# A change to a kernel

A Trainium2 kernel in Tile. Each change is traced through the code before it is run; then its result is given, and at the end why.

## The inputs

From the reference program:

~~~python
D_MODEL = 1024
BATCH = 1
SEQ = 1024
DEPTH = 1
GRID_W = 64
CTX_LEN = 256
S5_WIDTH = 512
S5_GROUP_CH = 16
S5_GROUPS = S5_WIDTH // S5_GROUP_CH
S5_STATE = 64
DT_MIN = 1e-3
DT_MAX = 1e-1
CONV_WIDTH = 512
CONV_K = 3
N_EXPERT_GROUPS = 4
EXPERTS_PER_GROUP = 8
N_EXPERTS = N_EXPERT_GROUPS * EXPERTS_PER_GROUP
EXPERT_FF = 512
TOP_K_IN_GROUP = 2
EXPERT_BLOCK = 128
IN_PROJ_WIDTH = S5_WIDTH + 3 * CONV_WIDTH + 2 * D_MODEL
ALPHA = (2.0 * DEPTH) ** 0.25
BETA = (8.0 * DEPTH) ** -0.25
LN_EPS = 1e-6
POS_BASE = 10000.0
kernel_name = 'hybrid_s5_shortconv_hmoe_prefix_block'
~~~

The reference program's inputs, by name, type and shape:

~~~text
x: float32 [1, 1024, 1024]
c: float32 [1, 1024]
ctx: float32 [1, 256, 1024]
c_ctx: float32 [1024]
w_ada: float32 [1, 1024, 6144]
b_ada: float32 [1, 6144]
w_in: float32 [1, 1024, 4096]
s5_log_dt_f: float32 [1, 32]
s5_a_re_f: float32 [1, 32, 64]
s5_a_im_f: float32 [1, 32, 64]
s5_b_re_f: float32 [1, 32, 64, 16]
s5_b_im_f: float32 [1, 32, 64, 16]
s5_c_re_f: float32 [1, 32, 16, 64]
s5_c_im_f: float32 [1, 32, 16, 64]
s5_log_dt_b: float32 [1, 32]
s5_a_re_b: float32 [1, 32, 64]
s5_a_im_b: float32 [1, 32, 64]
s5_b_re_b: float32 [1, 32, 64, 16]
s5_b_im_b: float32 [1, 32, 64, 16]
s5_c_re_b: float32 [1, 32, 16, 64]
s5_c_im_b: float32 [1, 32, 16, 64]
s5_d: float32 [1, 32, 16]
s5_w_glu_val: float32 [1, 512, 1024]
s5_w_glu_gate: float32 [1, 512, 1024]
conv_w: float32 [1, 3, 512]
conv_w_out: float32 [1, 512, 1024]
w_o: float32 [1, 1024, 1024]
ln1_g: float32 [1, 1024]
ln1_b: float32 [1, 1024]
router_w_group: float32 [1, 1024, 4]
router_b_group: float32 [1, 4]
router_w_expert: float32 [1, 1024, 32]
router_b_expert: float32 [1, 32]
exp_w_gate: float32 [1, 32, 1024, 512]
exp_w_up: float32 [1, 32, 1024, 512]
exp_w_down: float32 [1, 32, 512, 1024]
ln2_g: float32 [1, 1024]
ln2_b: float32 [1, 1024]
~~~

## The kernel

This version passes the check below. Parts that the changes do not touch are left out, as marked.

~~~python
import math
from itertools import count
from contextlib import ExitStack
import concourse.bass as bass
import concourse.tile as tile
from concourse import mybir
from concourse.masks import make_identity
from concourse._compat import with_exitstack
F32 = mybir.dt.float32
F32R = mybir.dt.float32r
BF16 = mybir.dt.bfloat16
I32 = mybir.dt.int32
AF = mybir.ActivationFunctionType
ALU = mybir.AluOpType
AX = mybir.AxisListType
PSUM = bass.MemoryType.PSUM
DRAM = bass.MemoryType.DRAM
P = 128
T = 1024
D = 1024
NT = T // P
NK = D // P
NE = 32
FF = 512
NPAIR = 16
CH = 8
NJ = T // CH
NJC = 32
ALPHA = 2.0 ** 0.25
EPS = 1e-6
# ... lines 31 to 36 stand in the diff
LN2_HI = 0.693359375
LN2_LO = -2.12194440054690e-4
INV2PI = 0.15915494309189535
C1 = 6.28125
C2 = 0.001934051513671875
C3 = 1.2556659146089e-06
@with_exitstack
def block_kernel(ctx: ExitStack, tc: tile.TileContext, I, out):
    nc = tc.nc
    V, S, G, PE = nc.vector, nc.scalar, nc.gpsimd, nc.tensor
    def pool(stack, name, bufs=1, **kw):
        return stack.enter_context(tc.tile_pool(name=name, bufs=bufs, reuse_waits="tile", **kw))
    const = pool(ctx, "const")
    scratch = pool(ctx, "scratch", space=DRAM)
    ld = nc.sync.dma_start
    def dram(name, shape, dtype=F32):
        return scratch.tile(shape, dtype, tag=name, name=name)
    def sb(pl, name, shape, dtype=F32, **kw):
        return pl.tile(shape, dtype, tag=kw.pop("tag", name), name=name, **kw)
    xs_d = dram("xs_d", [NT, P, D])
    x1_d = dram("x1_d", [NT, P, D])
    h2_d = dram("h2_d", [T, D])
    y_d = dram("y_d", [2 * T, D])
    sig_d = dram("sig_d", [16, P, T])
    w_d = [dram(f"w_d{q}", [2, 8, P, 384]) for q in range(4)]
# ... lines 62 to 65 left out
    ident = sb(const, "ident", [P, P])
    make_identity(nc, ident)
# ... lines 68 to 75 left out
    S.activation(sc, sc, AF.Silu)
    def split(hi, lo, src, eng=None):
        S.activation(hi, src, AF.Copy)
        (eng or V).tensor_tensor(lo, src, hi.bitcast(F32), op=ALU.subtract)
    def mm3(ps, a, b, first, last):
        PE.matmul(ps, a[0], b[0], start=first, stop=False)
        PE.matmul(ps, a[0], b[1], start=False, stop=False)
        PE.matmul(ps, a[1], b[0], start=False, stop=last)
    def warm(ps, us):
        for _ in range(round(us / 0.425)):
            PE.matmul(ps[:, 0:256], ident, ident.unsqueeze(1).to_broadcast([P, 2, P]), start=True, stop=True)
    def ln_stats(pl, src):
        st = sb(pl, "st", [P, 2, 6])
        V.bn_stats(st[:, 0, :], src[:, 0:512])
        V.bn_stats(st[:, 1, :], src[:, 512:1024])
        mv = sb(pl, "mv", [P, 2])
        V.bn_aggr(mv, st)
        ve = sb(pl, "ve", [P, 1])
        V.tensor_scalar(ve, mv[:, 1:2], EPS, None, op0=ALU.add)
        rs = sb(pl, "rs", [P, 1])
# ... lines 96 to 117 left out
    def prep_small(sp, sa, sbm):
# ... lines 119 to 122 left out
        dt, th, kk, mag, sn, cs, t1, t2 = (t(n) for n in ("dt", "th", "kk", "mag", "sn", "cs", "t1", "t2"))
        ki = sb(sp, "ki", sh, I32, bufs=1)
# ... lines 125 to 152 left out
        V.tensor_scalar(kk, th, INV2PI, MAGIC, op0=ALU.mult, op1=ALU.add)
        yield
        V.tensor_scalar(kk, kk, MAGIC, None, op0=ALU.subtract)
# ... lines 156 to 159 left out
        V.tensor_scalar(th, th, 0.5, None, op0=ALU.mult)
# ... lines 161 to 165 left out
        V.tensor_scalar(cs, t2, 1.0 / math.factorial(12), None, op0=ALU.mult)
        yield
        for n in range(5, 0, -1):
            sg = -1.0 if n % 2 else 1.0
            V.scalar_tensor_tensor(sn, sn, sg / math.factorial(2 * n + 1), t2, op0=ALU.add, op1=ALU.mult)
            yield
            V.scalar_tensor_tensor(cs, cs, sg / math.factorial(2 * n), t2, op0=ALU.add, op1=ALU.mult)
            yield
        V.scalar_tensor_tensor(t1, sn, 1.0, th, op0=ALU.add, op1=ALU.mult)
        yield
        V.tensor_scalar(cs, cs, 1.0, None, op0=ALU.add)
        yield
        V.scalar_tensor_tensor(sn, t1, 2.0, cs, op0=ALU.mult, op1=ALU.mult)
# ... lines 179 to 181 left out
        V.tensor_scalar(cs, t2, -2.0, 1.0, op0=ALU.mult, op1=ALU.add)
# ... lines 183 to 186 left out
        V.tensor_mul(abr, mag, cs)
# ... lines 188 to 255 left out
    RW, XT, XN, MR = {}, {}, {}, {}
    SEQ = [0, 1, 2, ("c", 0), ("c", 1), 3, 4, 5, 6, 7]
    def load_x(x):
        if x < len(SEQ):
            k = SEQ[x]
            XT[x] = sb(lp, "xt", [P, D], bufs=4)
            ld(XT[x], I["x"][k] if type(k) is int else I["ctx"][k[1]])
# ... lines 263 to 273 left out
    def ada_pe(g):
        w = RW.pop(("g", g))
        pr = sb(ps1, "pu", [P, 512], bufs=2)
        for k in range(NK):
            PE.matmul(pr[0:2, 0:256], sc[:, k, :], w[:, :, k, :], start=(k == 0), stop=(k == NK - 1))
        ROW[g] = sb(rawp, "row", [2, 256], bufs=3)
        S.activation(ROW[g], pr[0:2, 0:256], AF.Copy)
        if g:
            ada_tp(g - 1)
    def ada_tp(g):
        for z in range(2):
            PE.transpose(mt_ps[:, 2 * g + z, :], ROW[g][:, z * P:(z + 1) * P], ident[0:2, 0:2])
# ... lines 286 to 296 left out
    def ada_sum(d):
        for v in range(2):
            PE.matmul(mt_ps[:, 2 * GN + d, v:v + 1], ACC[d][:, v], ones, start=True, stop=True)
    ACC = []
    PP = {}
    def pos_pe(x):
        if x < len(SEQ) and type(SEQ[x]) is int:
            PP[x] = sb(ps1, "pp", [P, 512], bufs=2)
            PE.matmul(PP[x], sel[:, SEQ[x], :], cemb, start=True, stop=True)
    def pos_pool(x):
        if x < len(SEQ) and type(SEQ[x]) is int:
            G.tensor_tensor(XT[x][:, 0:512], XT[x][:, 0:512], posr, op=ALU.add)
    def ln_a(x):
        if x >= len(SEQ):
            return
        xt = XT[x]
        if x in PP:
            V.tensor_add(xt[:, 512:1024], xt[:, 512:1024], PP.pop(x))
            ld(xs_d[SEQ[x]], xt)
        MR[x] = ln_stats(lp, xt)
# ... lines 317 to 321 left out
    TP = {}
    def ln_p(x):
        if x < len(SEQ):
            xn = XN.pop(x)
            for q in range(2):
                TP[x, q] = sb(ps1, "tp", [P, 4, P], bufs=3)
                if q == 0 and x in (0, 2, 5):
                    warm(TP[x, q].rearrange("p a b -> p (a b)"), (0.85, 0, 2.1, 0, 0, 1.3)[x])
                for z in range(4):
                    PE.transpose(TP[x, q][:, z, :], xn[:, (4 * q + z) * P:(4 * q + z + 1) * P], ident)
    def ln_m(x):
        if x < len(SEQ):
            which = 0 if type(SEQ[x]) is int else 1
            for q in range(2):
                pt = TP.pop((x, q))
                TM[x, q] = sb(lp, "tm", [P, 4, P], bufs=3)
                for z in range(4):
                    c = 4 * q + z
                    S.activation(TM[x, q][:, z, :], pt[:, z, :], AF.Identity,
# ... lines 341 to 344 left out
    def ln_h(x, q, eng):
# ... lines 346 to 348 left out
        off = k * P if type(k) is int else CO + k[1] * P
        tm = TM.pop((x, q))
        a, b = hh[:, 4 * q:4 * q + 4, off:off + P], hl[:, 4 * q:4 * q + 4, off:off + P]
# ... lines 352 to 355 left out
    def split_u(i, eng):
        split(wuh[:, 2 * i:2 * i + 2], wul[:, 2 * i:2 * i + 2], RW.pop(("u", i)), eng)
    def gemm_x(i, mid=None):
# ... lines 359 to 361 left out
        for k in range(NK):
            if mid and k == 4:
                mid()
            mm3(pu, (hh[:, k, i * P:(i + 1) * P], hl[:, k, i * P:(i + 1) * P]), (wuh[:, k, :], wul[:, k, :]), k == 0, k == NK - 1)
        S.activation(uj[:, :, i, :], pu.rearrange("p (g c) -> p g c", c=16), AF.Copy)
    UT, UC = {}, {}
    def ctx_gemm(m):
        pu = sb(ps1, "pu", [P, 512], bufs=2)
        for k in range(NK):
            mm3(pu[:, 0:256], (wuh[:, k, m * P:(m + 1) * P], wul[:, k, m * P:(m + 1) * P]),
                (hh[:, k, CO:T], hl[:, k, CO:T]), k == 0, k == NK - 1)
        UT[m] = sb(lp, "ut", [P, 256])
        S.activation(UT[m], pu[:, 0:256], AF.Copy)
    def ctx_t1(m):
        UC[m] = ucj[m % 2]
        for q in range(2):
            pt = sb(ps1, "tp", [P, 4, P], bufs=3)
            for z in range(4):
                s_ = 4 * q + z
                PE.transpose(pt[0:NJC, z, :], UT[m][:, s_ * NJC:(s_ + 1) * NJC], ident)
            V.tensor_copy(UC[m][:, :, 4 * q:4 * q + 4, :].rearrange("p g s c -> p s g c"),
                          pt[0:NJC].rearrange("p s (g c) -> p s g c", c=16))
    def ctx_t2(m):
        pt = sb(ps1, "tp", [P, 512], bufs=3)
        for z in range(8):
            PE.transpose(pt[:, z * NJC:(z + 1) * NJC], UC[m][:, z].rearrange("p s c -> p (s c)"), ident[0:NJC, 0:NJC])
        split(uch[:, 8 * m:8 * m + 8], ucl[:, 8 * m:8 * m + 8], pt[:, 0:256].rearrange("p (a b) -> p a b", a=8))
# ... lines 389 to 398 left out
    def split_unit(i, eng=G):
        if i < len(UNITS):
            WS[i] = sb(wq, "wh", [P, NK, P], F32R), sb(wq, "wl", [P, NK, P], F32R)
            split(*WS[i], UW.pop(i), eng)
    CO = T - 2 * P
    small = prep_small(lp, sa, sbm)
# ... lines 405 to 407 left out
    def run(g):
        for _ in g:
            pass
    def weave2(*gens):
        live = list(gens)
        while live:
            for g in list(live):
                if next(g, live) is live:
# ... lines 416 to 437 left out
    def take(g, n):
        for _ in range(n):
            if next(g, MARK) is MARK:
# ... lines 441 to 446 left out
    weave2(chain(ada_dve(0), ada_dve(1)), take(small, 32))
    ln_a(0)
    ada_pe(3)
    weave2(ada_dve(2), take(small, 20))
# ... lines 451 to 475 left out
    hh = sb(hp, "hh", [P, NK, T], F32R)
    hl = sb(hp, "hl", [P, NK, T], F32R)
# ... lines 478 to 491 left out
    for x, k in enumerate(SEQ):
        load_x(x + 5)
        if x:
            ln_t(x + 1)
            if type(k) is int:
# ... lines 497 to 503 left out
        for _ in take(small, (12, 0, 1, 1, 1, 1, 1, 2, 40, 0)[x]):
# ... lines 505 to 523 left out
    def half_mm(i, n):
        pg = sb(psg, f"g{n}", [P, 512])
        wh, wl = WS[i]
        for k in range(NK):
            mm3(pg, (wh[:, k, :], wl[:, k, :]), (hh[:, k, n * 512:(n + 1) * 512], hl[:, k, n * 512:(n + 1) * 512]),
# ... lines 529 to 533 left out
    def post(i, n, pg):
        kind, m = UNITS[i]
        c = slice(n * 512, (n + 1) * 512)
        if kind == "m":
            sg = sb(sgp, "sg", [P, 512])
            S.activation(sg, pg, AF.Sigmoid)
            later(sig_d[m, :, c], sg)
        elif kind == "z":
            if n == 0:
                CV[m] = [sb(*((cvp, "z"), (cvp, "z"), (s5c, "uch"), (s5c, "ucl"))[m], [P, T])]
            S.activation(CV[m][0][:, c], pg, AF.Copy)
        elif kind == "c":
            v = CV[m][0]
            V.tensor_mul(v[:, c], pg, v[:, c])
            if n:
# ... lines 549 to 551 left out
                S.activation(ac, v, AF.Copy, scale=w1)
# ... lines 553 to 559 left out
        else:
            vb = sb(sgp, "sg", [P, 512])
# ... lines 562 to 565 left out
    def later(dst, src):
        DF.append((dst, src))
    def flush():
        for dst, src in DF:
            ld(dst, src)
        DF.clear()
    def half(before=(), after=()):
# ... lines 573 to 595 left out
    QN = 4
    full = [P, QN, CH, 16]
# ... lines 598 to 601 left out
    def cmul(eng, n, q, tab, d, lo, a, b, c_, d_, op_re, op_im):
        sl = slice(QN * q, QN * q + QN)
        def pw(r):
            return tab[:, d, r, sl, lo:lo + CH].unsqueeze(3).to_broadcast(full)
        def mt(ap):
            return ap[:, sl].unsqueeze(2).to_broadcast(full)
        re, im = (sb(sp, f"c{n}{z}", full, bufs=2 - n) for z in "ri")
        x, y = (sb(sp, f"c{z}", full) for z in "xy")
# ... lines 610 to 616 left out
    def prep_v(q, d):
# ... lines 618 to 622 left out
        for r in range(2):
            pt = sb(pst, "t", [P, 4, P])
            for z in range(4):
                PE.transpose(pt[:, z, :], vv[r][:, z].rearrange("p a b -> p (a b)"), ident)
            split(svh[:, :, r], svl[:, :, r], pt.rearrange("p z (g n) -> p (z g) n", g=2))
# ... lines 628 to 630 left out
    def prep_r(q):
# ... lines 632 to 639 left out
        rr = []
        for d in range(2):
# ... lines 642 to 645 left out
            rr.append(cmul(V, d, q, tab, d, lo, cr, ci, ni, cr, ALU.subtract, ALU.subtract))
        yield
        for d in range(2):
            if d == 0:
                k0 = sb(pst, "t", [P, 512])[0:32, 0:QN * 16].rearrange("p (a b) -> p a b", a=QN)
                for z in range(QN):
                    for n, (d_, r) in enumerate(((0, 0), (0, 1), (1, 0), (1, 1))):
                        PE.matmul(k0[:, z, :], bpd[d_][:, r, z, :], (scm[:, d_] if r == 0 else ncim[:, d_])[:, QN * q + z, :],
# ... lines 654 to 656 left out
            for z in range(4):
                for r in range(2):
                    PE.matmul(pk[0:32, z, :], bpd[d][:, r, z, :],
                              rr[d][r][:, z].rearrange("p a b -> p (a b)"), start=(r == 0), stop=(r == 1))
            dst = kk[:, :, 9:17, :] if d == 0 else kk[:, :, 0:8, :]
            S.activation(dst, pk[0:32].rearrange("p a (t c) -> p a t c", t=CH), AF.Copy)
            rh, rl = (sb(sk, f"r{x}{d}", [P, QN, 2, P], F32R) for x in "hl")
            for r in range(2):
                split(rh[:, :, r], rl[:, :, r], rr[d][r].rearrange("p q a b -> p q (a b)"))
# ... lines 666 to 669 left out
        kh, kl = (sb(sk, f"k{x}", [32, QN, 272], F32R) for x in "hl")
        split(kh, kl, kk.rearrange("p q t c -> p q (t c)"))
# ... lines 672 to 679 left out
    def ada_to(raw, pl):
        AR["raw"], AR["pl"] = raw, pl
    BR = {}
    def ada_rest(q):
# ... lines 684 to 686 left out
        if q % 2 == 0:
            BR[q // 2] = [sb(AR["pl"], "br", [1, 2 * P])]
            ld(BR[q // 2][0], I["b_ada"][0:1, 2048 + q * P:2048 + (q + 2) * P])
        whole = q < 8
        if not whole:
            acc = sb(AR["pl"], "acc", [P, P])
# ... lines 693 to 696 left out
        if q % 2 == 0:
            BR[q // 2].append(sb(AR["pl"], "mr", [1, 2 * P]))
        br, mr = BR[q // 2]
        pb = sb(pst, "t", [P, 512])
        if whole:
            for k in range(NK):
                PE.matmul(pb[0:1, 0:P], sc[:, k, 0:1], w[:, k, :], start=(k == 0), stop=(k == NK - 1))
        else:
            PE.matmul(pb[0:1, 0:P], ones, acc, start=True, stop=True)
# ... lines 706 to 711 left out
    def ada_start():
        g_ = next(aq, None)
        if g_ is not None:
# ... lines 715 to 727 left out
    before, after = [[] for _ in range(HP + 8)], [[] for _ in range(HP + 8)]
# ... lines 729 to 761 left out
    def in_a(pr, pt):
        for h in range(2):
            g = 2 * pr + h
            PE.transpose(pt[:, h * P:(h + 1) * P], uj[:, g].rearrange("p s c -> p (s c)"), ident)
        uh, ul = sb(s5w, "uh", [P, 2, P], F32R), sb(s5w, "ul", [P, 2, P], F32R)
        split(uh, ul, pt[:, 0:256].rearrange("p (a b) -> p a b", a=2))
        UP[pr] = uh, ul
    def in_b(pr):
# ... lines 770 to 775 left out
        for h in range(2):
            pv = sb(pst, "t", [P, 512])
            mm3(pv[:, 0:384], (uh[:, h, :], ul[:, h, :]), (wh[:, h, :], wl[:, h, :]), True, True)
            pvs.append(pv)
        pc = sb(pst, "t", [P, 512])
        for h in range(2):
            g = 2 * pr + h
            mm3(pc[0:NJC, h * 256:(h + 1) * 256], (uch[:, g, :], ucl[:, g, :]), (wh[:, h, 0:256], wl[:, h, 0:256]), True, True)
        for h in range(2):
            S.activation(vj[:, :, h, :], pvs[h][:, 0:256].rearrange("p (a b) -> p a b", a=4), AF.Copy)
            V.tensor_copy(uj[:, 2 * pr + h].rearrange("p s c -> p (s c)"), pvs[h][:, 256:384])
        V.tensor_copy(vjc, pc[0:NJC].rearrange("p (h a b) -> p a h b", h=2, a=4))
        VJ[pr] = vj, vjc
    def in_c(pr, pt):
        vj, vjc = VJ.pop(pr)
        pv = sb(pst, "t", [P, 4, P])
        pc = pt[:, 256:256 + 4 * NJC].rearrange("p (a b) -> p a b", a=4)
        for dr in range(4):
            PE.transpose(pv[:, dr, :], vj[:, dr].rearrange("p a b -> p (a b)"), ident)
        for dr in range(4):
            PE.transpose(pc[:, dr, :], vjc[:, dr].rearrange("p a b -> p (a b)"), ident[0:NJC, 0:NJC])
        for d in range(2):
            for src, dst, n in ((pv, vs, NJ), (pc, vc, NJC)):
                s_ = src[:, 2 * d:2 * d + 2, :]
                o_ = dst[:, 1:n + 1, :].rearrange("p j (d r q) -> p d r q j", d=2, r=2)[:, d, :, pr, :]
                if n == NJ:
                    S.activation(o_, s_ if d == 0 else s_[:, :, ::-1], AF.Copy)
# ... lines 803 to 815 left out
    for j in range(-2, NPAIR):
# ... lines 817 to 820 left out
        pt = sb(pst, "t", [P, 512])
        if j + 2 < NPAIR:
            in_a(j + 2, pt)
# ... lines 824 to 827 left out
        if j >= 0:
            in_c(j, pt)
# ... lines 830 to 841 left out
    def steps(n):
        for _ in range(n):
# ... lines 844 to 863 left out
    def ro_a(pr):
        if pr < NPAIR:
            sh_, sl_ = RS[pr] = sb(rp, "ssh", [P, 4, P], F32R), sb(rp, "ssl", [P, 4, P], F32R)
            for d in range(2):
                src = vs[:, 0:NJ, :].rearrange("p j (d r q) -> p d r q j", d=2, r=2)[:, d, :, pr, :]
                if d == 1:
                    src = src[:, :, ::-1]
                split(sh_[:, 2 * d:2 * d + 2], sl_[:, 2 * d:2 * d + 2], src, V if d and pr > 12 else G)
        yield
    def ro_b(pr):
        r = rpad[pr % 2]
        sh_, sl_ = RS.pop(pr)
        py = sb(pst, "t", [P, 512])[:, 0:256]
        warm(py, {0: 1.7, 9: 1.3, 12: 1.3, 13: 4.0, 15: 0.85}.get(pr, 0))
        for dr in range(4):
            mm3(py, (sh_[:, dr, :], sl_[:, dr, :]), (r[:, 0, dr, :], r[:, 1, dr, :]), dr == 0, dr == 3)
# ... lines 880 to 883 left out
        if pr % 4 == 3:
            m = pr // 4
            S.activation(ys[:, m].rearrange("p t (g c) -> p t g c", c=16),
# ... lines 887 to 906 left out
    gt = pool(gts, "gt", 2, side="right")
# ... lines 908 to 917 left out
    def ya_t(m):
        for q in range(2):
            pt = sb(pst, "t", [P, 4, P])
            for z in range(4):
                PE.transpose(pt[:, z, :], ys[:, m, 4 * q + z, :], ident)
            split(yh[:, m, q * 512:(q + 1) * 512], yl[:, m, q * 512:(q + 1) * 512], pt.rearrange("p a b -> p (a b)"))
    WN = ("w_cout", "w_gate", "w_val")
    GR, WG, SG, PS = {}, {}, {}, {}
    def glu_load(m, xs=(1, 2, 0)):
        for x in xs if m < NK else ():
            GR[m, x] = sb(ga, "gr", [P, 4, P])
            ld(GR[m, x], I[WN[x]][m])
    def glu_split(m, xs=(1, 2, 0), eng=V):
        for x in xs if m < NK else ():
            WG[m, x] = sb(gw if x else gw2, f"wh{x}", [P, 4, P], F32R), sb(gw if x else gw2, f"wl{x}", [P, 4, P], F32R)
            split(*WG[m, x], GR.pop((m, x)), eng)
# ... lines 934 to 936 left out
    def vb_split(i, eng):
        m, c = i // 2, slice((i % 2) * 512, (i % 2 + 1) * 512)
        split(vh[:, m, c], vl[:, m, c], GR.pop(("v", i)), eng)
    def sig_load(m, n):
        if m < NK:
            SG[m, n] = sb(gt, "sga", [P, 512]), sb(gt, "sgb", [P, 512])
            for t_, r in zip(SG[m, n], (m, 8 + m)):
                ld(t_, sig_d[r, :, n * 512:(n + 1) * 512])
    def glu_mm(m, n, x, ks=range(4)):
# ... lines 946 to 950 left out
        for k in ks:
            mm3(PS[m, n, x], (a[:, k, :], b[:, k, :]), (rh[:, k, c], rl[:, k, c]), k == 0, k == 3)
    def glu_post(m, n):
        sga, sgb = SG.pop((m, n))
        po, pg, pv = (PS.pop((m, n, x)) for x in range(3))
        sgm = sb(gt, "sgm", [P, 512])
        S.activation(sgm, pg, AF.Sigmoid)
        V.tensor_mul(sgm, sgm, sga)
        V.tensor_mul(sgb, po, sgb)
        V.tensor_mul(sga, pv, sgm)
        V.tensor_add(sga, sga, sgb)
        for z in range(4):
            split(MG[4 * n + z][:, 0, m, :], MG[4 * n + z][:, 1, m, :], sga[:, z * P:(z + 1) * P])
    VO = [0, 2, 4, 6, 1, 3, 5, 7]
    vl_ = iter(VO)
    def vb_step(i, eng):
        vb_split(VO[i], eng)
        x = next(vl_, None)
        if x is not None:
# ... lines 970 to 1011 left out
    tbf = sb(late, "tbf", [P, 2, NE, 3])
    tbi = sb(late, "tbi", [P, 2, NE, 3], I32)
    nbi = sb(late, "nbi", [P, NE], I32)
    nbm = sb(late, "nbm", [P, 1], I32)
    nbp = sb(late, "nbp", [P, NE], I32)
    rank = sb(late, "rank", [P, NT, 2])
    k2 = sb(late, "k2", [P, NT, 2, NE], BF16)
    vals = sb(late, "vals", [P, NT, 2, 6], BF16)
    iota = sb(late, "iota", [P, 2 * P])
    iotab = sb(late, "iotab", [P, 2 * P], BF16)
    bigp = pool(ctx, "big", NT)
    MG = [sb(bigp, "raw", [P, 2, NK, P], F32R) for _ in range(NT)]
# ... lines 1024 to 1027 left out
    for m in range(NK):
# ... lines 1029 to 1033 left out
        for n in range(2):
# ... lines 1035 to 1044 left out
            if m == 4 and n == 0:
                OW = [sb(hia, "hi", [P, D]) for _ in range(3)]
# ... lines 1047 to 1056 left out
    q1 = pool(ph5, "rq", side="right")
# ... lines 1058 to 1066 left out
    def wo_hi(i):
        WO[i] = granule(i)
        S.activation(WO[i][0], OW[i], AF.Copy)
# ... lines 1070 to 1079 left out
    lg = sb(q1, "lg", [P, NT, 36])
# ... lines 1081 to 1083 left out
    def load_xa(i):
        XA_[i] = sb(gt, "sga", [P, 512]), sb(gt, "sgb", [P, 512])
# ... lines 1086 to 1092 left out
    for n, nm in ((1, "sh2"), (2, "sc2")):
        bc[nm] = sb(op, nm, [P, D])
        ld(bc[nm], mod_d[n].partition_broadcast(P))
    V.tensor_scalar(bc["sc2"], bc["sc2"], 1.0, None, op0=ALU.add)
    rw = sb(op, "rw", [P, NK, 36])
    ld(rw, I["w_rt"])
    rb = sb(op, "rb", [P, 36])
    ld(rb, I["b_rt"].partition_broadcast(P))
    ii = sb(o2, "ht", [P, NK, P], bufs=1)[:, 0:2].rearrange("p a b -> p (a b)").bitcast(I32)
    G.iota(ii, [[1, 2 * P]], base=0, channel_multiplier=0)
    V.tensor_copy(iota, ii)
    V.tensor_copy(iotab, ii)
    i128 = sb(q1, "i128", [P, 8])
    V.tensor_scalar(i128, iota[:, 0:8], -BIG, None, op0=ALU.add)
    io8 = iota[:, 0:8]
    pid = nbm
    G.iota(pid, [[0, 1]], base=0, channel_multiplier=1)
    pidf = sb(q1, "pidf", [P, 1])
    V.tensor_copy(pidf, pid)
    lt = sb(q1, "lt", [P, P], BF16)
    V.tensor_scalar(lt, iota[:, 0:P], pidf, None, op0=ALU.is_gt)
    onb = sb(q1, "onb", [P, P], BF16)
    V.memset(onb, 1.0)
    mb = sb(q1, "mb", [P, NT, NE], BF16)
    V.tensor_scalar(vals[:, :, :, 0].rearrange("p a b -> p (a b)"), pidf.to_broadcast([P, 2 * NT]), 1.0, None, op0=ALU.add)
# ... lines 1118 to 1129 stand in the diff
        else:
            for x in range(2):
                yield V.tensor_scalar(oa[:, x], iotab, rank[:, i, x:x + 1], None, op0=ALU.is_equal)
        if not b0:
            warm(WB[0], 0.85)
        place_pe(i, oa, rr, ps)
    def place_pe(i, oa, rr, ps):
        for x in range(2):
            for b in range(2):
                PE.matmul(ps[b], oa[:, x, b * P:(b + 1) * P], rr[:, x].rearrange("p f e -> p (f e)"),
                          start=(i == 0 and x == 0 and b == 0), stop=(i == NT - 1 and x == 1 and b == 1))
    def decode(pl, ps, out, ints):
# ... lines 1142 to 1148 stand in the diff
            for dst in (out, ints)[::-1] if ints is not None else (out,):
                V.tensor_scalar(dst[:, b, :, 0], u[:, 0], -1.0, None, op0=ALU.add)
            yield
        for b, u in enumerate(us):
            V.tensor_copy(u[:, 2:6], ps[b].rearrange("p (f e) -> p f e", f=6)[:, 2:6])
            V.scalar_tensor_tensor(u[:, 2], u[:, 2], float(T), u[:, 0], op0=ALU.mult, op1=ALU.add)
            for dst in (out, ints) if ints is not None else (out,):
                V.tensor_scalar(dst[:, b, :, 1], u[:, 2], -1.0, None, op0=ALU.add)
            V.tensor_tensor(u[:, 3], u[:, 3], u[:, 4], op=ALU.add)
            V.tensor_tensor(out[:, b, :, 2], u[:, 3], u[:, 5], op=ALU.add)
    misc = sb(ps5, "misc", [P, 512])
    tabs = sb(ps5, "tabs", [P, 512])
    tabp = [tabs[:, b * 192:(b + 1) * 192] for b in range(2)]
    STOP = object()
    def route(i0, n):
        def t(name, *w):
            return sb(q1, name, [P, 4] + list(w))[:, 0:n]
        def bro(ap, w):
            return ap.to_broadcast([P, n, w])
        def first_max(src, w, mx, oh, after=()):
            io = i128[:, 0:w].unsqueeze(1).to_broadcast([P, n, w])
            tmp, idx = t(f"tmp{w}", w), t(f"idx{w}", 1)
            yield V.tensor_reduce(mx, src, axis=AX.X, op=ALU.max)
            yield V.tensor_tensor(tmp, src, bro(mx, w), op=ALU.is_equal)
            yield from after
            yield V.scalar_tensor_tensor(tmp, tmp, -BIG, io8[:, 0:w].unsqueeze(1).to_broadcast([P, n, w]), op0=ALU.mult, op1=ALU.add)
            yield V.tensor_reduce(idx, tmp, axis=AX.X, op=ALU.min)
            yield V.tensor_tensor(oh, io, bro(idx, w), op=ALU.is_equal)
# ... lines 1177 to 1179 left out
        ge, w1, w2, rs, gs = [t(f"{x}_{i0 // 7}", w) for x, w in (("ge", 4), ("w1", 2), ("w2", 2), ("rs", 1), ("gs", 1))]
        def group_gap():
            yield V.tensor_tensor(ge, gl, bro(gm, 4), op=ALU.subtract)
            S.activation(ge, ge, AF.Exp)
        def expert_gap():
            yield V.tensor_tensor(w1[:, :, 0:1], m2, m1, op=ALU.subtract)
            S.activation(w1[:, :, 1:2], w1[:, :, 0:1], AF.Exp)
        def weights():
            yield V.memset(w1[:, :, 0:1], 1.0)
            yield V.tensor_reduce(gs, ge, axis=AX.X, op=ALU.add)
            yield V.tensor_reduce(rs, w1, axis=AX.X, op=ALU.add)
# ... lines 1191 to 1197 left out
        pr = misc[:, 128:128 + 4 * NE].rearrange("p (n e) -> p n e", e=NE)
        def choose():
            yield from first_max(gl, 4, gm, go, group_gap())
            k2r = sb(gt, "sgm", [P, n, 2, NE])
# ... lines 1202 to 1204 left out
            yield V.tensor_reduce(es, es4.rearrange("p n g e -> p n e g"), axis=AX.X, op=ALU.add)
# ... lines 1206 to 1213 left out
            for i in range(n):
                for j in range(i0 + i):
                    PE.matmul(pr[:, i, :], onb, mb[:, j, :], start=(j == 0), stop=False)
                PE.matmul(pr[:, i, :], lt, mb[:, i0 + i, :], start=(i0 + i == 0), stop=True)
            yield STOP
            yield V.tensor_tensor(k2r, k2[:, ts], pr[:, 0:n].unsqueeze(2).to_broadcast([P, n, 2, NE]), op=ALU.mult)
            yield V.tensor_reduce(rank[:, ts], k2r, axis=AX.X, op=ALU.add)
        return choose(), weights()
    def tables(i0, n):
        for i in range(i0, i0 + n):
            rr, op_ = pick(q1, i)
            yield op_
            yield from place(q1, i, 0, rr, tabp)
    def affine(dst, src, mu, rs, gain, bias, eng):
        V.scalar_tensor_tensor(dst, src, mu, gain, op0=ALU.subtract, op1=ALU.mult)
        if eng is V:
            V.scalar_tensor_tensor(dst, dst, rs, bias, op0=ALU.mult, op1=ALU.add)
        else:
            S.activation(dst, dst, AF.Copy, scale=rs)
            G.tensor_tensor(dst, dst, bias, op=ALU.add)
    def gemm_o(i, mid=()):
        mid = dict(mid)
        pm = [sb(psb, f"pm{n}", [P, 512]) for n in range(2)]
        for k, n in [(k, n) for k in range(NK) for n in range(2)] if i < NT - 1 else [(k, n) for n in range(2) for k in range(NK)]:
# ... lines 1238 to 1240 left out
            if i == k == n == 0:
                warm(pm[0], 1.3)
                PE.matmul(pm[0], a[0], b[0], start=True, stop=False)
                warm(pm[1], 1.7)
                PE.matmul(pm[0], a[0], b[1], start=False, stop=False)
                PE.matmul(pm[0], a[1], b[0], start=False, stop=False)
            else:
                mm3(pm[n], a, b, k == 0, k == NK - 1)
        return pm
    def stats(src, out, st=None, fill=()):
        if st is None:
            st = sb(o2, "st", [P, 2, 6], bufs=4)
            for n in range(2):
                V.bn_stats(st[:, n, :], src[:, n * 512:(n + 1) * 512])
# ... lines 1255 to 1263 left out
        for _ in range(4):
            next(fill, None) if fill else None
        out.extend((mv[:, 0:1], rs))
    def affine_h(dst, src, mu, rs, gain, bias):
        a, b = slice(0, 640), slice(640, 1024)
        for c in (b, a):
            V.scalar_tensor_tensor(dst[:, c], src[:, c], mu, gain[:, c], op0=ALU.subtract, op1=ALU.mult)
        S.activation(dst[:, b], dst[:, b], AF.Copy, scale=rs)
# ... lines 1272 to 1299 left out
    def stage_ab(i, fill):
# ... lines 1301 to 1311 left out
        for _ in stats(tt, o, st, fill):
# ... lines 1313 to 1318 left out
        for _ in stats(x1, o, fill=fill):
# ... lines 1320 to 1323 left out
    HT = {}
    def stage_c1(i):
        ht = HT[i] = sb(o2, "ht", [P, NK, P], bufs=1)
        h2 = H2.pop(i)
        for q in range(2):
            pt = sb(ps5, "tp", [P, 4, P], bufs=2)
            for z in range(4):
                PE.transpose(pt[:, z, :], h2[:, (4 * q + z) * P:(4 * q + z + 1) * P], ident)
            S.activation(ht[:, 4 * q:4 * q + 4], pt, AF.Copy)
    def stage_c2(i):
        ht = HT.pop(i)
        pl = PL[i] = misc[:, 36 * (i % 3):36 * (i % 3) + 36]
        for k in range(NK):
            PE.matmul(pl, ht[:, k, :], rw[:, k, :], start=(k == 0), stop=(k == NK - 1))
    def logits(i, pl):
        V.tensor_add(lg[:, i, :], pl, rb)
        yield
    def weave(main, side, lead=0):
        for _ in range(lead):
            next(main, None)
        live = [main, side]
        while live:
            for g in list(live):
                if next(g, live) is live:
# ... lines 1348 to 1350 left out
    seq = [8 * (x % 4) + x // 4 for x in range(NE)]
    order = []
    for e in range(NE + 1):
        order += [(e, 0), (e, 1), (e - 1, 4), (e - 1, 5), (e, 2), (e, 3)]
    ahead = iter([x for x in order if 0 <= x[0] < NE])
    XL = []
    def dma_w():
        x = next(ahead, None)
        if x is not None:
            RAW[x] = sb(bigp, "raw", [P, 2 * D])
            ld(RAW[x], I["w_exp"][seq[x[0]], x[1]])
# ... lines 1362 to 1372 left out
    def first_hi(x):
        i, n = divmod(x, 2)
        GR.append(granule(x))
        S.activation(GR[x][0], RAW[0, i][:, n * D:(n + 1) * D], AF.Copy)
# ... lines 1377 to 1380 left out
    def gather(xg, e, b):
        if e < NE:
            G.indirect_dma_start(out=xg, out_offset=None, in_=h2_d,
                                 in_offset=bass.IndirectOffsetOnAxis(ap=tbi[:, b, seq[e], 0:1], axis=0),
# ... lines 1385 to 1387 left out
    PL = {}
    def until_stop(g):
        for x in g:
            if x is STOP:
                return
            yield x
    def run(g):
        for _ in g:
            pass
    def take_lo(xs, eng):
        for x in xs:
# ... lines 1399 to 1435 left out
    stage_c1(7)
    for x in range(2, 5):
        first_hi(x)
    stage_c2(7)
    warm(WB[0], 0.85)
    weave2(fill, tables(0, 4))
    run(until_stop(r1))
    run(logits(7, PL[7]))
    warm(WB[0], 1.7)
    weave2(until_stop(r2), chain(r1, w1, tables(4, 3), w2))
    run(until_stop(r2))
    warm(WB[0], 0.85)
    for x in range(5, 8):
        first_hi(x)
    rr7 = pick(q1, 7)[0]
    run(r2)
    run(place(q1, 7, 0, rr7, tabp))
    dec = decode(None, tabp, tbf, tbi)
    next(dec)
    gather(xgs[0], 0, 0)
    run(dec)
    pc = misc[:, 128:128 + NE]
    for i in range(NT):
        PE.matmul(pc, onb, mb[:, i, :], start=(i == 0), stop=(i == NT - 1))
# ... lines 1460 to 1465 stand in the diff
    V.tensor_tensor(nbp[:, 0:NE - 1], nbs[:, 0:NE - 1], nbs[:, 1:NE], op=ALU.max)
    take_lo(range(2), V)
    ph5.close()
    gts.close()
    mo = ExitStack()
    psm = pool(mo, "psm", space=PSUM)
    xgp = pool(mo, "xg", side="right")
    ws_ = ExitStack()
    wk = pool(ws_, "wk", side="right")
    hi2, lo2 = pool(mo, "hi2", 2), pool(mo, "lo2", 2)
    xos = [sb(xgp, f"xo{i}", [P, D]) for i in range(2)]
    xgs += [sb(xgp, f"xg{i}", [P, D]) for i in range(1, NX)]
    def spl(e, i, parts=(0, 1), refill=True):
        if e >= NE:
            return
        for n in parts:
            a, b = granule(next(gi) % (NK + 2))
            split(a, b, RAW[e, i][:, n * D:(n + 1) * D], G if (i, n) in POOL_LO else V)
            SP[e, i, n] = (a, b)
        if 1 in parts:
            del RAW[e, i]
            if refill:
                dma_w()
# ... lines 1489 to 1516 stand in the diff
            w = piece(e, 4 + k // 2, k % 2, D)
            for n in range(2):
                c = slice(n * 512, (n + 1) * 512)
                mm3(py[n], (hs[0][:, k, :], hs[1][:, k, :]), (w[0][:, c], w[1][:, c]), k == 0, k == 3)
    def weigh(py, e, b):
        yt = sb(wk, "yt", [P, D])
        for n in range(2):
            c = slice(n * 512, (n + 1) * 512)
            V.scalar_tensor_tensor(yt[:, c], py[n], tbf[:, b, seq[e], 2:3], g2[:, c], op0=ALU.mult, op1=ALU.mult)
        return yt
    def emit(py, e, b):
        scatter(weigh(py, e, b), e, b)
    def scatter(yt, e, b):
        G.indirect_dma_start(out=y_d, out_offset=bass.IndirectOffsetOnAxis(ap=tbi[:, b, seq[e], 1:2], axis=0),
                             in_=yt, in_offset=None, bounds_check=2 * T - 1, oob_is_err=False)
    def over(e, q, banks):
# ... lines 1533 to 1540 stand in the diff
        V.tensor_copy(tbf[:, 1, seq[e], :], full[:, 2, seq[e], :])
        V.tensor_copy(tbi[:, 1, seq[e], :], full[:, 2, seq[e], :])
# ... lines 1543 to 1562 stand in the diff
                          start=(k == 0), stop=(k == 3))
        emit(banks2, e, 1)
    NBV = {}
    def get_nb(e):
        if e not in NBV:
            NBV[e] = load_nb(e)
        return NBV[e]
    def load_pair(e):
# ... lines 1571 to 1576 stand in the diff
    XA = xhalf(xgs[0], 0)
    take_lo((2, 3), V)
    XB = xhalf(xgs[0], 1)
# ... lines 1580 to 1587 stand in the diff
    for e in range(2):
        nb = get_nb(e)
        with tc.If(nb > 1):
            gather(xos[e], e, 1)
    take_lo((6, 7), V)
    gather(xgs[0], NX, 0)
    zt = sb(wk, "yt", [P, D])
    G.memset(zt, 0.0)
    scatter(zt, NE - 1, 0)
    nb = get_nb(0)
    with tc.If(nb > 1):
        over(0, 0, GU[1])
    spl(1, 0)
# ... lines 1601 to 1612 stand in the diff
            with tc.If(nb > 2):
                for i in range(12):
                    ld(wf[i], I["w_exp"][seq[e], i // 2, :, (i % 2) * D:(i % 2 + 1) * D])
                with tc.For_i(2, nb, 1):
                    more(e, wf, GU[0], GU[1])
    def y_load(i):
        for n, y in enumerate(YT[i]):
            ld(y, y_d[n * T + i * P:n * T + (i + 1) * P, :])
    def y_raw():
        y = sb(bigp, "raw", [P, 2, D])
        YT.append((y[:, 0], y[:, 1]))
# ... lines 1624 to 1657 stand in the diff
            if nxt:
                with tc.If(get_nb(e + 1) > 1):
                    over(e + 1, 0, A)
        if not nxt:
            down(e, hs, ybank)
            wf = sum([list(granule(next(gi) % (NK + 2), F32)) for _ in range(6)], [])
            with tc.If(load_nb(nbm) > 2):
                overflow(wf)
            for _ in range(3):
                y_raw()
            YT += [wf[2 * i:2 * i + 2] for i in range(5)]
            for i in range(NT):
                y_load(i)
            tk = sb(wk, "tk", [P, NT])
            V.scalar_tensor_tensor(tk, iota[:, 0:NT], -float(P), tbf[:, 0, seq[e], 0:1].to_broadcast([P, NT]), op0=ALU.mult, op1=ALU.add)
# ... lines 1673 to 1680 stand in the diff
            emit(ybank, e, 0)
        spl(e + 2, 0)
    def y_add(i):
        if i < NT:
            for eng, c in ((G, slice(0, YC)), (V, slice(YC, D))):
                eng.tensor_tensor(YT[i][0][:, c], YT[i][0][:, c], YT[i][1][:, c], op=ALU.add)
    def y_sum(i):
        if i < NT:
            V.scalar_tensor_tensor(XL[i // 2][:, i % 2], XL[i // 2][:, i % 2], ALPHA, YT[i][0], op0=ALU.mult, op1=ALU.add)
    banks = [GU[0], GU[1], [sb(psm, "tp", [P, 512], bufs=2) for _ in range(2)], ybank]
    def y_pe(i, first):
        for n in range(2) if i < NT else ():
            c = slice(n * 512, (n + 1) * 512)
            a, b = (oh[:, i * P:(i + 1) * P], yt[:, c]) if first else (ident, XL[i // 2][:, i % 2, c])
            PE.matmul(banks[i % 4][n], a, b, start=first, stop=not first)
    YC = 640
    yt = weigh(ybank, NE - 1, 0)
    for i in range(3):
        y_pe(i, True)
    for i in range(2):
        y_add(i)
        y_sum(i)
        y_pe(i, False)
    y_add(2)
# ... lines 1705 to 1707 left out
    for i in range(NT):
        ps_ = banks[i % 4]
        st = sb(wk, "st", [P, 2, 6], bufs=2)
        for n in range(2):
            V.bn_stats(st[:, n, :], ps_[n])
        mv, ve, rs = sb(wk, "mv", [P, 2], bufs=2), sb(wk, "ve", [P, 1], bufs=2), sb(wk, "rs", [P, 1], bufs=2)
# ... lines 1714 to 1723 left out
        for n in range(2)[::-1]:
            c = slice(n * 512, (n + 1) * 512)
            V.scalar_tensor_tensor(x2[:, c], ps_[n], mv[:, 0:1], XL[4][:, 0, c], op0=ALU.subtract, op1=ALU.mult)
            if n or i < NT - 1:
                S.activation(x2[:, c], x2[:, c], AF.Copy, scale=rs)
# ... lines 1729 to 1736 left out
def _layout(inputs):
# ... lines 1738 to 1753 left out
    for nm in ("s5_a_re", "s5_a_im"):
        a += [hn(f[f"{nm}_{d}"][0]) for d in "fb"]
    a += [hn(np.repeat(f[f"s5_log_dt_{d}"][0][:, None], 64, 1)) for d in "fb"]
    o["s5_a"] = c(np.stack(a, 1))
    o["s5_b"] = c(np.stack([hn(f[f"s5_b_{r}_{d}"][0]) for r in ("re", "im") for d in "fb"], 1))
    o["s5_c"] = c(np.stack([hn(f[f"s5_c_{r}_{d}"][0].transpose(0, 2, 1)) for r in ("re", "im") for d in "fb"], 1))
# ... lines 1760 to 1768 left out
    ex = np.empty((NE, 6, P, 2048), f["exp_w_gate"].dtype)
    for x, n in enumerate(("exp_w_gate", "exp_w_up")):
        ex[:, x:4:2] = f[n][0].reshape(NE, 2, 4, P, FF).transpose(0, 1, 3, 2, 4).reshape(NE, 2, P, 2048)
    ex[:, 4:6] = f["exp_w_down"][0].reshape(NE, 2, 2, P, D).transpose(0, 1, 3, 2, 4).reshape(NE, 2, P, 2048)
# ... lines 1773 to 1801 left out
~~~

## The check

Each version is built for the chip and then run in the instruction-level simulator with its race detector on. The run must end, and the outputs must be finite and agree with the reference within bounds. A version can fail by a data race, a semaphore race, a deadlock, NaN or inf, wrong values, a read of memory that it has not written, or a refusal by the build. The simulator fills memory that was never written with NaN and refuses most reads of bytes that still belong to an earlier tile. Tile gives a tile its slot at its first write; tiles of one tag take their slots in the order in which the code first writes them, while other ready work may be reordered; a deadlock over slots is found when the kernel is built.

## Change 1, to the kernel above

~~~diff
--- before.py
+++ after.py
@@ -31,6 +31,7 @@
 SLOTS = 128
 NB = 8
 BIG = 128.0
+HB = 64
 HUGE = 1e30
 MAGIC = 12582912.0
 LOG2E = 1.4426950408889634
@@ -1118,12 +1119,12 @@
     V.tensor_copy(vals[:, :, :, 1], iota[:, 0:NT].unsqueeze(2).to_broadcast([P, NT, 2]))
     V.tensor_copy(vals[:, :, :, 2], iota[:, 0:2].unsqueeze(1).to_broadcast([P, NT, 2]))
     def pick(pl, i):
-        rr = sb(pl, "rr", [P, 2, 6, NE], BF16, bufs=3)
+        rr = sb(pl, "rr", [P, 2, 6, NE], BF16, bufs=3) if pl is q1 else pl
         return rr, V.tensor_tensor(rr, k2[:, i].unsqueeze(2).to_broadcast([P, 2, 6, NE]),
                                    vals[:, i].unsqueeze(3).to_broadcast([P, 2, 6, NE]), op=ALU.mult)
     WB = []
     def place(pl, i, b0, rr, ps):
-        oa = sb(pl, "oa", [P, 2, 2 * P], BF16, bufs=3)
+        oa = sb(pl, "oa", [P, 2, 2 * P], BF16, bufs=3) if pl is q1 else pl
         if b0:
             yield V.scalar_tensor_tensor(oa, iota.unsqueeze(1).to_broadcast([P, 2, 2 * P]), float(SLOTS * b0),
                                          rank[:, i].unsqueeze(2).to_broadcast([P, 2, 2 * P]), op0=ALU.add, op1=ALU.is_equal)
@@ -1142,7 +1143,7 @@
         us = []
         for b in range(2):
             v = ps[b].rearrange("p (f e) -> p f e", f=6)
-            u = sb(pl, f"u{b}", [P, 6, NE], bufs=1) if pl else sb(gt, "sgm", [P, 6, NE])
+            u = pl[b] if pl else sb(gt, "sgm", [P, 6, NE])
             us.append(u)
             V.tensor_copy(u[:, 0:2], v[:, 0:2])
             V.scalar_tensor_tensor(u[:, 0], u[:, 1], float(P), u[:, 0], op0=ALU.mult, op1=ALU.add)
@@ -1460,6 +1461,12 @@
     V.tensor_scalar(nbi, pc, 127.0, None, op0=ALU.add)
     V.tensor_scalar(nbi, nbi, 7, None, op0=ALU.logical_shift_right)
     V.tensor_reduce(nbm, nbi, axis=AX.X, op=ALU.max)
+    nbh = iotab[:, 0:2 * NE].bitcast(I32)
+    V.tensor_scalar(nbh, pc, HB - 1.0, None, op0=ALU.add)
+    V.tensor_scalar(nbh, nbh, 6, None, op0=ALU.logical_shift_right)
+    few = iotab[:, 2 * NE:6 * NE].bitcast(F32).rearrange("p (b e) -> p b e", b=2)
+    for b in range(2):
+        V.tensor_scalar(few[:, b], pc, float(b * P + HB), None, op0=ALU.is_le)
     by_seq = nbi.rearrange("p (g m) -> p m g", g=4)
     nbs = lg[:, 0, 0:NE].bitcast(I32)
     V.tensor_copy(nbs.rearrange("p (m g) -> p m g", g=4), by_seq)
@@ -1489,28 +1496,48 @@
     def piece(e, i, k, n):
         z, w = n * k // D, n * k % D
         return tuple(t_[:, w:w + n] for t_ in SP[e, i, z])
+    both = sb(xgp, "both", [P, P])
+    V.memset(both, 0.0)
+    V.tensor_reduce(both[:, 0:HB], ident.rearrange("p (t x) -> p t x", x=2), axis=AX.X, op=ALU.add)
+    V.tensor_sub(both, both, ident)
     def xhalf(xg, q, nm="x"):
-        x = q if nm == "x" else 0
-        xh, xl = sb(wk, f"{nm}h{x}", [P, 4, P], F32R), sb(wk, f"{nm}l{x}", [P, 4, P], F32R)
+        xs = sb(wk, f"{nm}{q if nm == 'x' else 0}", [P, 4, P, 2], F32R)
         pt = sb(psm, "tp", [P, 4, P], bufs=2)
         for z in range(4):
             PE.transpose(pt[:, z, :], xg[:, (4 * q + z) * P:(4 * q + z + 1) * P], ident)
-        split(xh, xl, pt)
-        return xh, xl
-    def part(e, q, o, xs, ps_):
-        for z in range(4):
-            mm3(ps_, (xs[0][:, z, :], xs[1][:, z, :]), piece(e, 2 * q + o, z, FF), q == 0 and z == 0, q == 1 and z == 3)
-    def act(pgu, nm="sg"):
-        sg = sb(wk, nm, [P, FF])
-        S.activation(sg, pgu[0], AF.Silu)
-        V.tensor_mul(sg, sg, pgu[1])
-        return sg
-    def hsplit(hf, a="hh", b="hl"):
+        split(xs[:, :, :, 0], xs[:, :, :, 1], pt)
+        return xs
+    def part(e, q, os, xs, banks, blk=0):
+        nb = load_nbh(e)
+        with tc.If(nb < 2 * blk + 2) as small:
+            for o in os:
+                for z in range(4):
+                    w = piece(e, 2 * q + o, z, FF)
+                    for x in range(2):
+                        PE.matmul(banks[o], xs[:, z, 0:HB].rearrange("p t x -> p (t x)"), w[x], start=(q == 0 and z == 0 and x == 0),
+                                  stop=(q == 1 and z == 3 and x == 1))
+        with small.Else():
+            for o in os:
+                for z in range(4):
+                    mm3(banks[o], (xs[:, z, :, 0], xs[:, z, :, 1]), piece(e, 2 * q + o, z, FF),
+                        q == 0 and z == 0, q == 1 and z == 3)
+    def copies(e, pgu, nm="s", blk=0):
+        fm = sb(wk, nm + "m", [P, P])
+        V.scalar_tensor_tensor(fm, both, few[:, blk, seq[e]:seq[e] + 1], ident, op0=ALU.mult, op1=ALU.add)
+        cs = [sb(wk, nm + x, [P, FF]) for x in "gu"]
+        for c, ps_ in zip(cs, pgu):
+            S.activation(c, ps_, AF.Copy)
+        return cs, fm
+    def fold(cs, a="hh", b="hl"):
+        (g, u), fm = cs
         a, b = sb(wk, a, [P, 4, P], F32R), sb(wk, b, [P, 4, P], F32R)
-        pt = sb(psm, "tp", [P, 4, P], bufs=2)
-        for k in range(4):
-            PE.transpose(pt[:, k, :], hf[:, k * P:(k + 1) * P], ident)
-        split(a, b, pt)
+        pts = [sb(psm, "tp", [P, 4, P], bufs=2) for _ in range(2)]
+        for src, pt in ((g, pts[0]), (u, pts[1])):
+            for k in range(4):
+                PE.matmul(pt[:, k, :], src[:, k * P:(k + 1) * P], fm, start=True, stop=True)
+        S.activation(g, pts[0].rearrange("p a b -> p (a b)"), AF.Silu)
+        V.tensor_mul(g, g, pts[1].rearrange("p a b -> p (a b)"))
+        split(a, b, g.rearrange("p (a b) -> p a b", a=4))
         return a, b
     def down(e, hs, py):
         for k in range(4):
@@ -1533,8 +1560,7 @@
         if q == 0:
             warm(banks[0], 1.3)
         xs = xhalf(xos[e % 2], q, "o")
-        for o in range(2):
-            part(e, q, o, xs, banks[o])
+        part(e, q, range(2), xs, banks, 1)
     full = xgs[0][:, 0:NB * NE * 3].rearrange("p (b e f) -> p b e f", b=NB, e=NE)
     def more(e, wf, banks, banks2):
         sh = sb(wk, "shift", [P, NB - 2, 3])
@@ -1543,20 +1569,23 @@
         V.tensor_copy(sh[:, 0:NB - 3], full[:, 3:NB, seq[e], :])
         V.tensor_copy(full[:, 2:NB - 1, seq[e], :], sh[:, 0:NB - 3])
         gather(xos[0], e, 1)
-        def tr(src, nm, n):
-            o = sb(wk, nm, [P, 4, P])
+        def tr(src, n):
+            o = sb(wk, "ou", [P, FF]).rearrange("p (a b) -> p a b", a=4)
             pt = sb(psm, "tp", [P, 4, P], bufs=2)
             for z in range(4):
                 PE.transpose(pt[:, z, :], src[:, (4 * n + z) * P:(4 * n + z + 1) * P], ident)
             S.activation(o, pt, AF.Copy)
             return o
         for q in range(2):
-            xt = tr(xos[0], "xf", q)
+            xt = tr(xos[0], q)
             for o in range(2):
                 for z in range(4):
                     PE.matmul(banks[o], xt[:, z, :], wf[2 * (2 * q + o) + z // 2][:, (z % 2) * FF:(z % 2 + 1) * FF],
                               start=(q == 0 and z == 0), stop=(q == 1 and z == 3))
-        ht = tr(act(banks, "so"), "xf", 0)
+        so = sb(wk, "og", [P, FF])
+        S.activation(so, banks[0], AF.Silu)
+        V.tensor_mul(so, so, banks[1])
+        ht = tr(so, 0)
         for k in range(4):
             for n in range(2):
                 PE.matmul(banks2[n], ht[:, k, :], wf[8 + k][:, n * 512:(n + 1) * 512],
@@ -1571,6 +1600,8 @@
         return nc.values_load(nbp[0:1, e:e + 1], min_val=0, max_val=NB)
     def load_nb(e):
         return nc.values_load(nbi[0:1, seq[e]:seq[e] + 1] if type(e) is int else e[0:1, :], min_val=0, max_val=NB)
+    def load_nbh(e):
+        return nc.values_load(nbh[0:1, seq[e]:seq[e] + 1], engines=[mybir.EngineType.PE], min_val=0, max_val=2 * NB)
     GU = [[sb(psm, f"{x}{i}", [P, FF]) for x in "gu"] for i in range(2)]
     ybank = [sb(psm, f"y{n}", [P, 512]) for n in range(2)]
     warm(ybank[0], 4.7)
@@ -1580,8 +1611,7 @@
     for e in range(1, NX):
         G.memset(xgs[e], 0.0)
         gather(xgs[e], e, 0)
-    for o in range(2):
-        part(0, 0, o, XA, GU[0][o])
+    part(0, 0, range(2), XA, GU[0])
     for x in xos:
         G.memset(x, 0.0)
     take_lo((4, 5), V)
@@ -1601,12 +1631,16 @@
     YT = []
     def overflow(wf):
         tp = [GU[1][0][:, b * 192:(b + 1) * 192] for b in range(2)]
+        cv = xos[1]
+        u6 = [cv[:, b * 192:(b + 1) * 192].rearrange("p (f e) -> p f e", f=6) for b in range(2)]
+        rr = cv[:, 384:576].bitcast(BF16).rearrange("p (x f e) -> p x f e", x=2, f=6)
+        oa = cv[:, 576:832].bitcast(BF16).rearrange("p (x s) -> p x s", x=2)
         for b0 in range(2, NB, 2):
             for i in range(NT):
-                rr, _ = pick(wk, i)
-                for _ in place(wk, i, b0, rr, tp):
+                pick(rr, i)
+                for _ in place(oa, i, b0, rr, tp):
                     pass
-            for _ in decode(wk, tp, full[:, b0:b0 + 2], None):
+            for _ in decode(u6, tp, full[:, b0:b0 + 2], None):
                 pass
         for e in range(NE):
             nb = load_nb(e)
@@ -1624,34 +1658,35 @@
     for e in range(NE):
         nxt = e + 1 < NE
         A, B = GU[e % 2], GU[(e + 1) % 2]
-        part(e, 1, 0, XB, A[0])
         if nxt:
             XA = xhalf(xgs[(e + 1) % NX], 0)
-        part(e, 1, 1, XB, A[1])
+        part(e, 1, range(2), XB, A)
+        cs = copies(e, A)
         spl(e + 1, 1)
         with tc.If(get_nb(e) > 1):
             over(e, 1, B)
-            sgo = act(B, "so")
+            cso = copies(e, B, "o", 1)
         if not nxt:
             spl(e, 4)
             spl(e, 5)
-        sg = act(A)
         if nxt:
             spl(e, 4)
-        if nxt:
-            part(e + 1, 0, 0, XA, B[0])
-        hs = hsplit(sg)
+            part(e + 1, 0, (0,), XA, B)
+        hs = fold(cs)
         if e + 2 < NE:
             with tc.If(get_nb(e + 2) > 1):
                 gather(xos[e % 2], e + 2, 1)
         if nxt:
             spl(e, 5)
+            part(e + 1, 0, (1,), XA, B)
+        with tc.If(get_nb(e) > 1):
+            h_ = fold(cso, "oh", "ol")
+        if nxt:
             XB = xhalf(xgs[(e + 1) % NX], 1)
             gather(xgs[(e + 1) % NX], e + 1 + NX, 0)
-            part(e + 1, 0, 1, XA, B[1])
+            down(e, hs, ybank)
         with tc.If((load_pair(e) if nxt else get_nb(e)) > 1):
             with tc.If(get_nb(e) > 1):
-                h_ = hsplit(sgo, "oh0", "ol0")
                 banks = [sb(psm, "tp", [P, 512], bufs=2) for _ in range(2)]
                 down(e, h_, banks)
                 emit(banks, e, 1)
@@ -1673,8 +1708,6 @@
             oh = xgs[2]
             for i in range(NT):
                 V.tensor_scalar(oh[:, i * P:(i + 1) * P], iota[:, 0:P], tk[:, i:i + 1], None, op0=ALU.is_equal)
-        if nxt:
-            down(e, hs, ybank)
         spl(e + 1, 2)
         spl(e + 1, 3)
         if nxt:
~~~

### Trace

1. Hunks in order.
- `HB = 64` added.
- `pick`, `place`, `decode` take ready buffers in place of the `wk` tags `rr`, `oa`, `u0`, `u1`.
- `nbh` and `few` are laid over `iotab` and filled from `pc`.
- `both` [P,P] in `xgp`; `xhalf` gives one interleaved F32R tile [P,4,P,2] (tags `x0`, `x1`, `o0`); `part` branches on a count loaded on PE; `act`/`hsplit` become `copies`/`fold` (tags `sm sg su om og ou hh hl oh ol`, two `tp` banks).
- `over` calls the new `part`; `more` uses `og`/`ou`; `load_nbh` added; the first `part` call is merged.
- `overflow` scratch lives in `xos[1]`.
- The main loop is reordered; `down(e, hs, ybank)` moves ahead of the pair `If`.

2. Does laying `nbh`/`few` over `iotab` destroy live data? `iotab` is BF16 [P,256]. `iotab[:, 0:64]` is 128 bytes, 32 int32 words; `iotab[:, 64:192]` is 256 bytes, 64 fp32 words, the 2 x 32 of `few`. Both start 4-byte aligned and do not overlap. The printed reader of `iotab` is the `b0 == 0` arm of `place`, last run by `run(place(q1, 7, 0, rr7, tabp))`, before the new writes in code; Tile orders that write after read. `overflow` starts at `b0 = 2`, which reads `iota`.

3. Do the two thresholds agree? `nbh` = (count+63)>>6. For blk 0, `nb < 2` means count <= 64; `few[:, 0]` is `pc <= 64`. For blk 1, `nb < 4` means count <= 192; `few[:, 1]` is `pc <= 192`. Count 64 gives 127>>6 = 1, count 65 gives 2, count 0 gives 0. The greatest count 1024 gives 16 = 2*NB, inside `max_val`. Both are indexed by `seq[e]`, as `nbi` is. `pc` is read before `ph5.close()`.

4. Is the narrow product right? `xs[:, z, 0:HB]` flattened is 128 columns: t0 hi, t0 lo, t1 hi, and so on to t63 lo. Output row 2t holds hi times (wh+wl), row 2t+1 holds lo times (wh+wl). All 128 rows of the bank are written, with `start` only at q=0, z=0, x=0 and stop at q=1, z=3, x=1. Both q halves of one expert and block test the same stored count, so both take the same arm. Each o owns its own bank, so the zero region clears nothing else.

5. Does `fold` bring the rows back? `both[p,t]` for t<64 is the sum of `ident[p,2t]` and `ident[p,2t+1]`, 1 when p//2 = t; columns 64 to 127 are 0 from the memset. `tensor_sub` removes `ident`. With few=1, `fm` is the pair matrix, zero in columns 64 up; with few=0 it is `ident`. `matmul(pt[:, k, :], src[:, k*P:...], fm)` gives [ff, token], the sum of rows 2t and 2t+1. Silu is taken after the sum, and the gate and up paths are folded separately. Slots 64 up become 0, and they hold no token. The layout [ff part, k, token] is what `down` needs as `hs[0][:, k, :]`.

6. Operand legality. `fm` and `src` are F32, both sides alike. In `mm3` the stationary `xs[:, z, :, 0]` is F32R with step 2, element-aligned. `V.tensor_mul(g, g, pts[1]...)` has one PSUM input. `split(xs[..., 0], xs[..., 1], pt)` matches [P,4,P] on all sides, writing SBUF. The four single matmuls in one `tp` bank each use `start=True`; that clears bits, not data, as the Trainium skill's PSUM page says, and nothing accumulates there.

7. Slots. `fold` holds both `tp` buffers; is a third wanted while it holds them? Matmuls fill the pair, then `S.activation` and `V.tensor_mul` read them and nothing else is allocated in between. XA's `tp` ends at its split. The overflow `banks` come after XB's `xhalf`. `g` is rewritten by Silu after PE read it as the stationary operand, a write after read that Tile tracks. `cso` is written in one `If` on `get_nb(e) > 1` and read in a later `If` of the same value, so it is never read unwritten; `h_` likewise.

8. Granules: each `spl` takes 2 of the index ring of 10, so a reuse reaches five `spl` calls back (`granule` itself is left out). `spl(e,5)` replaces (e,2), read by `part(e, 1, range(2), ...)` and `over(e,1,B)`, both earlier. `spl(e+1,3)` replaces (e+1,0), read by `part(e+1, 0, (0,), ...)` and by `over(e+1,0,A)` in the pair `If`, both earlier. `spl(e+1,1)` replaces (e-1,4), read by the `down` calls of the trip before. No write is coded ahead of a reader, so no cycle appears.

9. Banks. At e=0, A=GU[0], B=GU[1]. `copies(0, A)` reads A; `over(0,1,B)` writes B, then `copies(0,B,"o",1)` reads B; only then `part(1,0,(0,),XA,B)` starts B. `over(1,0,A)` later refills A. A middle trip swaps them. At e=31 no `part(32)` exists, and `down(31, hs, ybank)` stays in the `not nxt` arm. The moved `down` for e<31 follows `spl(e,5)` and the emission of `ybank` for e-1, and precedes `emit(ybank, e, 0)`.

10. Tile `x0`: at trip e, XA for e+1 replaces XA for e, whose last read is `part(e, 0, (1,), ...)` in the trip before. `x1`: XB is rewritten after `part(e,1,...)` read it.

11. `overflow` scratch: 2*192 fp32 for `u6`, then 384:576 gives 384 BF16 = 2*6*32, then 576:832 gives 512 BF16 = 2*256; 832 <= 1024. The last read of `xos[1]` as tokens is `over(31,1)`, earlier; `more` gathers into `xos[0]`. Single buffering only serialises V and PE.

12. `wk` space: removed rr 2304, oa 3072, u 1536, sg+so 4096, xf 2048 = 13056. Added sm 512, sg+su 4096, om 512, og+ou 4096, oh+ol 4096, and `both` 512 in `xgp` = 13824 (old `oh0`/`ol0` were shared with `xhalf` and pass into `o0`). Growth is 768 bytes; the total cannot be formed from printed lines.

13. PE-only branch: `load_nbh` gives the register to PE alone, and both arms of `tc.If(nb < ...)`/`small.Else()` hold only PE matmuls. `Else` directly follows its `If`. Loads inside an `If` occur already in `overflow`.

14. Weighing: no fault found. Riskiest is the PE-only branch deciding the row layout that `fm` must match; step 3's equal thresholds close it. Remaining doubts are the 768 bytes and the builder's handling of the one-engine `If`. The forecast is a pass.

Verdict before the run: it passes the check (chance of passing: 77 in 100).

### Result

The version passed the check.

## Why change 1 passed

A near version was refused by the build:

~~~text
AssertionError: matmul: the stationary operand (lhsT) lowers to [[1024, 128], [128, 2], [1, 64]], which must be a [K, M] pattern with exactly one free dimension (got 3 dims including the partition dim); slice or rearrange lhsT so its free dims merge (the compiler back end: "RHS AP can only have one free dimension")
  line 1828, in kernel: _build(nc, arrays)
  line 1821, in _build: block_kernel(tc, I, out)
  line 1615, in block_kernel: part(0, 0, range(2), XA, GU[0])
  line 1518, in part: PE.matmul(banks[o], xs[:, z, :, 0:HB], w[x], start=(q == 0 and z == 0 and x == 0),
~~~

From that version to this one (the hunks that bear on the fault; 6 others are left out):

~~~diff
--- before.py
+++ after.py
@@ -1499,13 +1499,12 @@
     both = sb(xgp, "both", [P, P])
     V.memset(both, 0.0)
-    for x in range(2):
-        V.tensor_add(both[:, 0:HB], both[:, 0:HB], ident[:, x * HB:(x + 1) * HB])
+    V.tensor_reduce(both[:, 0:HB], ident.rearrange("p (t x) -> p t x", x=2), axis=AX.X, op=ALU.add)
     V.tensor_sub(both, both, ident)
     def xhalf(xg, q, nm="x"):
-        xs = sb(wk, f"{nm}{q if nm == 'x' else 0}", [P, 4, 2, P], F32R)
+        xs = sb(wk, f"{nm}{q if nm == 'x' else 0}", [P, 4, P, 2], F32R)
         pt = sb(psm, "tp", [P, 4, P], bufs=2)
         for z in range(4):
             PE.transpose(pt[:, z, :], xg[:, (4 * q + z) * P:(4 * q + z + 1) * P], ident)
-        split(xs[:, :, 0], xs[:, :, 1], pt)
+        split(xs[:, :, :, 0], xs[:, :, :, 1], pt)
         return xs
     def part(e, q, os, xs, banks, blk=0):
@@ -1516,10 +1515,10 @@
                     w = piece(e, 2 * q + o, z, FF)
                     for x in range(2):
-                        PE.matmul(banks[o], xs[:, z, :, 0:HB], w[x], start=(q == 0 and z == 0 and x == 0),
+                        PE.matmul(banks[o], xs[:, z, 0:HB].rearrange("p t x -> p (t x)"), w[x], start=(q == 0 and z == 0 and x == 0),
                                   stop=(q == 1 and z == 3 and x == 1))
         with small.Else():
             for o in os:
                 for z in range(4):
-                    mm3(banks[o], (xs[:, z, 0], xs[:, z, 1]), piece(e, 2 * q + o, z, FF),
+                    mm3(banks[o], (xs[:, z, :, 0], xs[:, z, :, 1]), piece(e, 2 * q + o, z, FF),
                         q == 0 and z == 0, q == 1 and z == 3)
     def copies(e, pgu, nm="s", blk=0):
~~~

The easiest place to break was the stationary operand of the narrow arm. One matmul must take the hi and lo parts of 64 tokens together, as 128 columns.

The near version kept `xs` as `[P, 4, 2, P]` and passed `xs[:, z, :, 0:HB]`. That covers 2 halves at step 128 with 64 elements each. The message prints it as `[[1024, 128], [128, 2], [1, 64]]`. The free dims cannot merge, because step 128 is not 64 x 1, and the build stopped in `part(0, 0, range(2), XA, GU[0])`. The deciding rule comes from the message: lhsT must have "exactly one free dimension".

This version stores `[P, 4, P, 2]`. `xs[:, z, 0:HB].rearrange("p t x -> p (t x)")` is then 64 x 2 adjacent elements, one run of 128 at step 1. The other arm's `xs[:, z, :, 0]` is 128 elements at step 2, also one free dim.

The new layout reorders the output rows: token t lies in rows 2t and 2t+1, no longer t and 64+t. The matrix that sums them had to change with it. `V.tensor_reduce(both[:, 0:HB], ident.rearrange("p (t x) -> p t x", x=2), ...)` puts a 1 where p//2 = t, which matches. The two old halves of `ident` would have added rows of different tokens.

On a chip. No chip run of this version is shown, and a pass in the simulator leaves that open.

The trace in hindsight. The forecast was right. Steps 4 and 5 decided it: the interleaved rows and the pair matrix agree. Step 4 did flatten the operand to "128 columns", but no step stated that lhsT may have only one free dimension, the rule the near version broke. Of the stationary operand step 6 checked only dtype, step and alignment, and step 14 ranked another risk first.

Two steps are false at the ends of the loop. Step 10: "whose last read is `part(e, 0, (1,), ...)` in the trip before". At e = 0 it is `part(0, 0, range(2), XA, GU[0])`, before the loop; the write still comes later. Step 8: "`spl(e,5)` replaces (e,2)" fails at e = 31. There `spl(32, 0)` and `spl(32, 1)` return at `if e >= NE:` and take nothing, so by the step's own count of five calls `spl(31, 5)` replaces (30,4), whose readers, the `down` calls of trip 30, are earlier too. At e = 0 there is also no (-1,4) for `spl(1, 1)` to replace.

The result settles that the extra 768 bytes (13824 against 13056) fit and that the build takes the one-engine `If`. Step 8 rested on `granule`, which is left out.

To carry over. When a matmul's stationary operand is packed from two parts, check that its free dims merge into a single step and count; if the packing order changes, check that the matrix which later sums the rows follows the same order.
